# A change to a kernel

A Trainium2 kernel in raw Bass for eight cores. Each change is traced through the code before it is run; then its result is given, and at the end why.

## The inputs

From the reference program:

~~~python
D_MODEL = 1024
BATCH = 8
SEQ = 4096
DEPTH = 1
HEAD_DIM = 64
A_HEADS = D_MODEL // (2 * HEAD_DIM)
A_KV_HEADS = max(1, A_HEADS // 4)
A_WINDOW = 128
B_HEADS = D_MODEL // (2 * HEAD_DIM)
B_PATTERNS = ((128, 1), (512, 4), (2048, 16))
BLOCK = 128
ROPE_THETA = 10000.0
EPS = 1e-6
NEG = -1e30
A_WIDTH = A_HEADS * HEAD_DIM
A_KV_WIDTH = A_KV_HEADS * HEAD_DIM
B_WIDTH = B_HEADS * HEAD_DIM
MIX_WIDTH = A_WIDTH + B_WIDTH
IN_SPLITS = (A_WIDTH, A_KV_WIDTH, A_KV_WIDTH, A_WIDTH, B_WIDTH, B_WIDTH, B_WIDTH, B_WIDTH)
IN_WIDTH = sum(IN_SPLITS)
def setup_inputs(seed: int = 0) -> dict:
    key = jax.random.key(seed)
    ks = jax.random.split(key, 10)
    f32 = jnp.float32
    x = jax.random.normal(ks[0], (BATCH, SEQ, D_MODEL), f32)
    norm_gain = 1.0 + 0.1 * jax.random.normal(ks[1], (DEPTH, D_MODEL), f32)
    w_in = jax.random.normal(ks[2], (DEPTH, D_MODEL, IN_WIDTH), f32) * D_MODEL ** -0.5
    q_norm_a = 1.0 + 0.1 * jax.random.normal(ks[3], (DEPTH, HEAD_DIM), f32)
    k_norm_a = 1.0 + 0.1 * jax.random.normal(ks[4], (DEPTH, HEAD_DIM), f32)
    sinks_a = 0.5 * jax.random.normal(ks[5], (DEPTH, A_HEADS), f32)
    q_norm_b = 1.0 + 0.1 * jax.random.normal(ks[6], (DEPTH, HEAD_DIM), f32)
    k_norm_b = 1.0 + 0.1 * jax.random.normal(ks[7], (DEPTH, HEAD_DIM), f32)
    w_out = jax.random.normal(ks[8], (DEPTH, MIX_WIDTH, D_MODEL), f32) * MIX_WIDTH ** -0.5
    return {"x": x, "norm_gain": norm_gain, "w_in": w_in,
            "q_norm_a": q_norm_a, "k_norm_a": k_norm_a, "sinks_a": sinks_a,
            "q_norm_b": q_norm_b, "k_norm_b": k_norm_b, "w_out": w_out}
~~~

## The kernel

This version passes the check below. Parts that the changes do not touch are left out, as marked.

~~~python
import math
import numpy as np
import ml_dtypes
import concourse.bass as bass
import concourse.mybir as mybir
from collections import namedtuple
from contextlib import ExitStack
from concourse.bass_utils import run_bass_kernel_spmd
F32 = mybir.dt.float32
BF16 = mybir.dt.bfloat16
AF = mybir.ActivationFunctionType
ALU = mybir.AluOpType
S = 4096
D = 1024
E_IN = 3328
NCORES = 8
EPS = 1e-6
TB = 512
NTB = S // TB
NR, NA, NJJ = 4, 4, 32
C_QA, C_KA, C_VA, C_GA, C_QB, C_KB, C_VB, C_GB = 0, 512, 640, 768, 1280, 1792, 2304, 2816
QA, QB, KB = ([(_c + 128 * _i, _g, _k, _t + _i) for _i in range(4)]
              for _c, _g, _k, _t in ((C_QA, 0, "q", 0), (C_QB, 2, "q", 4), (C_KB, 3, "k", 1)))
# ... lines 24 to 44 stand in the diff
    x = dt("x", [S, D], F32, "ExternalInput")
    w_in = dt("w_in", [D, E_IN], F32, "ExternalInput")
    w_out = dt("w_out", [D, D], F32, "ExternalInput")
    gain_b = dt("gain_b", [128, D], F32, "ExternalInput")
    gvec = dt("gvec", [128, 4], F32, "ExternalInput")
    sinks_rep = dt("sinks_rep", [128, 4], F32, "ExternalInput")
    cosT = dt("cosT", [128, S], F32, "ExternalInput")
    sinT = dt("sinT", [128, S], F32, "ExternalInput")
    masks = dt("masks", [NMASK, 128, 2, 512], BF16, "ExternalInput")
    bones = dt("bones", [128, 128], BF16, "ExternalInput")
    rmat = dt("rmat", [128, 128], BF16, "ExternalInput")
    ident = dt("ident", [128, 128], BF16, "ExternalInput")
    out = dt("out", [S, D], F32, "ExternalOutput")
    QTs = dt("QTs", [8, 128, S], BF16, "Internal")
    KTs = dt("KTs", [5, 128, S], BF16, "Internal")
    GTs = dt("GTs", [8, 128, S], BF16, "Internal")
    VAs = dt("VAs", [S, 128], BF16, "Internal")
    VBs = dt("VBs", [S, 4, 128], BF16, "Internal")
    MTs = dt("MTs", [8, 128, S // 2], BF16, "Internal")
    with ExitStack() as ctx:
        sem = lambda n: ctx.enter_context(nc.semaphore(n))
        sems = lambda n, k: [sem(f"{n}{i}") for i in range(k)]
        sb = lambda n, s, d: ctx.enter_context(nc.sbuf_tensor(n, s, d))
# ... lines 68 to 76 left out
        d_wo = sem("d_wo")
        P = project(nc, sem, sems, dict(x=x, w_in=w_in, gain_b=gain_b, gvec=gvec, cosT=cosT, sinT=sinT, bones=bones,
                                        rmat=rmat, ident=ident, QTs=QTs, KTs=KTs, GTs=GTs, VAs=VAs, VBs=VBs), PB)
        A = attend(nc, sem, sems, dict(masks=masks, sinks_rep=sinks_rep, w_out=w_out, QTs=QTs, KTs=KTs, GTs=GTs,
                                       VAs=VAs, VBs=VBs, MTs=MTs), AB, P, d_wo)
        O = output(nc, sem, sems, dict(x=x, MTs=MTs, out=out), OB, A, d_wo)
        def tensor(e):
            P["tensor"](e)
            A["tensor"](e)
            O["tensor"](e)
        def scalar(e):
            P["scalar"](e)
            A["scalar"](e)
            O["scalar"](e)
        def vector(e):
            P["vector"](e)
            A["vector"](e)
            O["vector"](e)
        def gpsimd(e):
            P["gpsimd"](e)
            A["gpsimd"](e)
        def sync(e):
            P["sync"](e, lambda: A["sync"](e, True))
            A["sync"](e, False)
            O["sync"](e)
        with nc.Block() as block:
            block.tensor(tensor)
            block.scalar(scalar)
            block.vector(vector)
# ... lines 106 to 112 stand in the diff
        tr_ps = [c0.enter_context(nc.psum_tensor(f"tr_ps{i}", [128, 8, 128], BF16)) for i in range(4)]
    ps = lambda n, s: c1.enter_context(nc.psum_tensor(n, s, F32))
    return dict(
        w16=sb("w16", [128, 8, E_IN], BF16), gainb=sb("gainb", [128, D], F32), gv=sb("gv", [128, 4], F32),
        bones_sb=sb("bones_sb", [128, 128], BF16), rmat_sb=sb("rmat_sb", [128, 128], BF16),
        ident_sb=sb("ident_sb", [128, 128], BF16),
# ... lines 119 to 125 stand in the diff
        rinv=[sb(f"rinv{i}", [128, TB], F32) for i in range(NCH)], ta=[sb(f"ta{i}", [128, TB], F32) for i in range(NCH)],
        tb=[sb(f"tb{i}", [128, TB], F32) for i in range(NCH)], tc=[sb(f"tc{i}", [128, TB], F32) for i in range(NCH)],
# ... lines 128 to 134 stand in the diff
    w16, gainb, gv, bones_sb, rmat_sb, ident_sb = (B[n] for n in ("w16", "gainb", "gv", "bones_sb", "rmat_sb", "ident_sb"))
    xt, xs16, junk16, ss, rstd, xsT = (B[n] for n in ("xt", "xs16", "junk16", "ss", "rstd", "xsT"))
    cosb, sinb, sq16, qc16, rinv, ta, tb, tc = (B[n] for n in ("cosb", "sinb", "sq16", "qc16", "rinv", "ta", "tb", "tc"))
    o16, kp16, g16, vst, vast = (B[n] for n in ("o16", "kp16", "g16", "vst", "vast"))
    tr_ps, pj_ps, ms_ps, rot_ps = (B[n] for n in ("tr_ps", "pj_ps", "ms_ps", "rot_ps"))
# ... lines 140 to 156 stand in the diff
        if k >= NSO:
            if is_q(k - NSO):
                e.wait_ge(d_o16[k % NSO], 16 * qs_of_slot(k - NSO))
            else:
                e.wait_ge(s_kp, ks_upto(k - NSO))
    def wait_pj_free(e, g):
        if g < NPJ:
# ... lines 164 to 183 stand in the diff
            e.dma_start(out=xt[k % NXT][32 * a:32 * a + 32, :], in_=xv[k // 4][k % 4][a]).then_inc(d_xt[k % NXT], 16)
    def stored(e, n):
        for s in range(NSO):
            e.wait_ge(d_o16[s], 16 * sum(is_q(k) for k in range(s, n * NQK, NSO)))
        for s in range(NKP):
# ... lines 189 to 196 stand in the diff
            wait_pj_free(e, g)
            wait_xsT(e, n)
# ... lines 199 to 205 stand in the diff
            e.wait_ge(s_sq, k + 1)
            if k >= 2:
                e.wait_ge(s_lnv, k - 1)
            e.matmul(ms_ps[k % 2][:], lhsT=bones_sb[:], rhs=sq16[k % NCH][:], start=True, stop=True).then_inc(s_ms, 1)
            e.wait_ge(s_qc, k + 1)
            if k >= 2:
                e.wait_ge(s_tb, k - 1)
            e.matmul(rot_ps[k % 2][:], lhsT=rmat_sb[:], rhs=qc16[k % NCH][:], start=True, stop=True).then_inc(s_rot, 1)
        def project_vb(n, g, j):
            wait_pj_free(e, g)
            if n == 0:
# ... lines 217 to 231 stand in the diff
            e.wait_ge(s_xs16, j + 1)
            for c in range(8):
                i = e.transpose(out=tr_ps[j][:, c, :], in_=xs16[j][:, c * 128:(c + 1) * 128], identity=ident_sb[:])
            i.then_inc(s_tr, 1)
        for g, (n, kind, i) in enumerate(GROUPS):
            if kind == "qk":
                project_fm(n, g, QK[i][0])
            elif kind == "vb":
# ... lines 240 to 249 stand in the diff
            if k >= 1:
                e.wait_ge(s_ss, k)
            e.activation(out=junk16[:], in_=xt[k % NXT][:], func=AF.Square, accum_out=ss[:, k:k + 1]).then_inc(s_ss, 1)
        def rms(k0, k1):
            e.wait_ge(s_ss, k1)
            e.activation(out=rstd[:, k0:k1], in_=ss[:, k0:k1], func=AF.Ln, scale=1.0 / D, bias=EPS).then_inc(s_ln, k1 - k0)
# ... lines 256 to 262 stand in the diff
                e.wait_ge(d_const, 3 * 16)
            if k >= NCH:
                e.wait_ge(s_ms, k - NCH + 1)
            e.activation(out=sq16[cs][:], in_=pj(g)[:], func=AF.Square).then_inc(s_sq, 1)
            if k >= NCH:
                e.wait_ge(s_rot, k - NCH + 1)
# ... lines 269 to 276 stand in the diff
                e.wait_ge(s_o16, k - NCH + 1)
# ... lines 278 to 297 stand in the diff
            load_x_tile(e, k)
        for j in range(4):
            squares(j)
# ... lines 301 to 340 stand in the diff
                e.wait_ge(d_cs[n % 2], 32 * (n // 2 + 1))
            if k >= NCH:
# ... lines 343 to 367 stand in the diff
                e.wait_ge(d_vast, 16 * n)
            e.tensor_copy(out=vast[:], in_=pj(g)[:].rearrange("p (j e) -> p j e", j=4)).then_inc(s_va, 1)
# ... lines 370 to 400 stand in the diff
            cs = k % NCH
            e.wait_ge(s_ta, k + 1)
            e.wait_ge(s_tb, k + 1)
            if k >= NCH:
                e.wait_ge(s_o16, k - NCH + 1)
            e.tensor_tensor(out=tc[cs][:], in0=ta[cs][:], in1=tb[cs][:], op=ALU.add).then_inc(s_tc, 1)
        def to_token_order(k):
            x = ks_upto(k) - 1
            e.wait_ge(s_o16, k + 1)
            if x >= NKP:
                e.wait_ge(d_kp[x % NKP], 16 * (x // NKP))
# ... lines 412 to 425 stand in the diff
        vav = T["VAs"].rearrange("(n j a r) e -> n a j r e", j=NJJ, a=NA, r=NR)
        def load_x(k):
            if k >= NXT:
                e.wait_ge(s_xs16, k - NXT + 1)
# ... lines 430 to 440 stand in the diff
                e.dma_start(out=T["QTs"][QK[i][3]][:, cols], in_=o16[k % NSO][:]).then_inc(d_o16[k % NSO], 16)
            else:
                x = ks_upto(k) - 1
# ... lines 444 to 492 stand in the diff
NMASK = 6
LAG, NP = 3, 6
NWIN, NU = 2, 16
Job = namedtuple("Job", "u w c dil n r half mask col0 group first last")
Group = namedtuple("Group", "u w c kind n r last fin")
def make_jobs():
    jobs, groups = [], []
    for u in range(NU):
        w, c = u // 8, u % 8
        plans = []
        if c >= 4:
            for r in range(NR):
                plans.append(("res", 0, r, [(16, 0, r, h, M_B16, 0) for h in range(2)] if w else [(16, 0, r, 0, M_B16F, 0)]))
        for n in range(4 * w, 4 * w + 4):
            m1 = M_A1 if c < 4 else M_B1
            work = [(1, n, 0, h, m1, 128 if n == 0 and h == 0 else 0) for h in range(2)]
            if c >= 4:
                work += [(4, n, 0, h, M_B4, 0) for h in range(2)] if n else [(4, n, 0, 0, M_B4F, 0)]
            plans.append(("tok", n, 0, work))
        for kind, n, r, work in plans:
            for i, (dil, jn, jr, half, mask, col0) in enumerate(work):
                jobs.append(Job(u, w, c, dil, jn, jr, half, mask, col0, len(groups), i == 0, i == len(work) - 1))
            fin = sum(g.kind == "tok" for g in groups)
            groups.append(Group(u, w, c, kind, n, r, len(jobs) - 1, fin))
    return jobs, groups
JOBS, GROUPS_OUT = make_jobs()
NJ = len(JOBS)
ENDS = {g.last: i for i, g in enumerate(GROUPS_OUT)}
NFIN = sum(g.kind == "tok" for g in GROUPS_OUT)
UEND = [1 + max(k for k, j in enumerate(JOBS) if j.u == u) for u in range(NU)]
FEND = [4 * (u + 1) for u in range(NU)]
def attention_buffers(nc, ctx, E):
    sb = lambda n, s, d: ctx.enter_context(nc.sbuf_tensor(n, s, d))
    W = S // NWIN
    B = dict(E)
    B["Pb"] = [sb(f"Pb{i}", [128, 2, 512], BF16) for i in range(NP)]
    B["tot"] = [sb(f"tot{i}", [128, 2, TB], F32) for i in range(2)]
    B["Rt"] = [sb(f"Rt{i}", [128, TB], F32) for i in range(2)]
    B["M1"] = [sb(f"M1_{i}", [128, TB], F32) for i in range(2)]
    B["Mx"] = [sb(f"Mx{i}", [128, TB], BF16) for i in range(2)]
# ... lines 533 to 546 left out
def attend(nc, sem, sems, T, B, P, d_wo):
# ... lines 548 to 551 left out
    d_c2, d_mb = sem("d_c2"), sem("d_mb")
    d_q, d_k, d_g, d_mx = sems("d_q", 2), sems("d_k", 2), sems("d_g", 2), sems("d_mx", 2)
    d_v1, d_v4, d_v16 = sems("d_v1", 2), sems("d_v4", 2), sems("d_v16", 2)
    s_sink, s_ones = sem("s_sink"), sem("s_ones")
    s_st, s_exp, s_mask, s_pv = sem("s_st"), sem("s_exp"), sem("s_mask"), sem("s_pv")
    s_read = sem("s_read")
    s_ln, s_rec, s_m1, s_mg = sem("s_ln"), sem("s_rec"), sem("s_m1"), sem("s_mg")
# ... lines 559 to 567 left out
    def tensor(e):
        def scores(k):
            J = JOBS[k]
            sl, st = J.u % 2, st_ps[k % 2]
            if k == 0:
                e.wait_ge(P["s_g16"], 8 * NTB)
# ... lines 574 to 580 left out
            def qk(t0, queries, col, width):
                for h in range(2):
                    p = slice(64 * h, 64 * h + 64)
                    i = e.matmul(st[:, h, col:col + width], lhsT=Kc[sl][p, t0:t0 + 127 * J.dil + 1:J.dil],
# ... lines 585 to 587 left out
            if J.dil == 1:
                def run(kb, qb, m, col):
                    return qk(TB * J.n + 128 * kb, lambda t: tokens(t)[:, nq, :, 8 * qb:8 * (qb + m)], col, 128 * m)
# ... lines 591 to 595 left out
            elif J.dil == 4:
                def res(n, r, col):
                    return qk(TB * n + r, lambda t: quarter(t)[:, nq, r, :], col, 128)
# ... lines 599 to 605 left out
            else:
                def res16(w, a, col):
                    return qk(W * w + 4 * a + J.r, lambda t: tokens(t)[:, :, 4 * J.r + a, :], col, 128)
# ... lines 609 to 616 left out
        def values(k):
# ... lines 618 to 627 left out
            if k == 0:
                e.wait_ge(s_ones, 1)
                e.wait_ge(P["s_lnv"], NTB * NQK)
                e.wait_ge(P["s_tb"], NTB * NQK)
                e.wait_ge(P["s_va"], NTB)
            if J.first:
                wait_banks_free(e, J.group)
            def pv(v, col, width, at):
                begin = J.first and col == J.col0
                for t in range(2):
                    for h in range(2):
                        p = slice(64 * h, 64 * h + 64)
                        i = e.matmul(at(ol[p, t, :]), lhsT=ones_sb[:] if t else v[h], rhs=pb[:, h, col:col + width],
                                     start=begin, stop=J.last and col + width == 512, skip_group_check=True)
# ... lines 642 to 647 left out
            if J.dil == 1:
                def run(kb, qb, m, col):
                    tile = heads(V1[sl][:, 4 * (J.n - 4 * J.w) + kb + 1, :])
                    return pv(tile, col, 128 * m,
# ... lines 652 to 657 left out
            elif J.dil == 4:
                def res(n, r, col):
                    tile = heads(V4[sl][:, r, n - 4 * J.w + 1, :])
                    return pv(tile, col, 128, lambda t: t[:, 128 * r:128 * r + 128])
# ... lines 662 to 668 left out
            else:
                def res16(w, a, col):
                    tile = heads(V16[sl][:, 4 * a + J.r, w, :])
                    return pv(tile, col, 128,
# ... lines 673 to 688 left out
    def scalar(e):
# ... lines 690 to 698 left out
        def reciprocal(g):
            G = GROUPS_OUT[g]
# ... lines 701 to 703 left out
            if G.c < 4:
                e.wait_ge(s_pv, G.last + 1)
                e.activation(out=Rt[f % 2][:], in_=ol_ps[g % 2][:, 1, :], func=AF.Ln,
                             bias=sinkb[:, G.c:G.c + 1]).then_inc(s_ln, 1)
# ... lines 708 to 712 left out
        for k in range(NJ + LAG + 3):
# ... lines 714 to 716 left out
            if g is not None and GROUPS_OUT[g].kind == "tok" and GROUPS_OUT[g].c >= 4:
# ... lines 718 to 721 left out
    def vector(e):
# ... lines 723 to 732 left out
        def keep_residues(g):
            G = GROUPS_OUT[g]
# ... lines 735 to 740 left out
        def add_residues(g):
            G = GROUPS_OUT[g]
# ... lines 743 to 747 left out
            e.tensor_tensor(out=tot[f % 2][:], in0=ol_ps[g % 2][:], in1=acc[:, :, TB * nq:TB * nq + TB],
                            op=ALU.add).then_inc(s_read, 1)
        def divide(g):
            G = GROUPS_OUT[g]
# ... lines 752 to 757 left out
        for k in range(NJ + LAG + 4):
            if k < NJ:
                mask(k)
            g = ended(k, 3)
            if g is not None and GROUPS_OUT[g].kind == "tok" and GROUPS_OUT[g].c >= 4:
                divide(g)
            g = ended(k, 1)
            if g is not None and GROUPS_OUT[g].c < 4:
                divide(g)
            g = ended(k, 0)
            if g is not None and GROUPS_OUT[g].kind == "res":
                keep_residues(g)
            elif g is not None and GROUPS_OUT[g].c >= 4:
                add_residues(g)
    def gpsimd(e):
        e.memset(ones_sb[:], 1.0).then_inc(s_ones, 1)
        wo_view = T["w_out"].rearrange("(c p) e -> p c e", p=128)
        for G in GROUPS_OUT:
            if G.kind == "res":
                continue
# ... lines 778 to 784 stand in the diff
            e.wait_ge(d_g[G.u % 2], 16 * (G.u // 2 + 1))
            if G.w == 0:
                if f >= 2:
                    e.wait_ge(d_mx[b], 16 * (f // 2))
                e.tensor_tensor(out=Mx[b][:], in0=M1[b][:], in1=Gc[G.u % 2][:, TB * nq:TB * nq + TB], op=ALU.mult).then_inc(s_mg, 1)
                e.wait_ge(s_mg, f + 1)
                e.dma_start(out=T["MTs"][G.c][:, TB * G.n:TB * G.n + TB], in_=Mx[b][:]).then_inc(d_mx[b], 16)
            else:
                e.tensor_tensor(out=mixw[:, G.c, TB * nq:TB * nq + TB], in0=M1[b][:], in1=Gc[G.u % 2][:, TB * nq:TB * nq + TB],
                                op=ALU.mult).then_inc(s_mg, 1)
        for b in range(2):
            e.wait_ge(d_mx[b], 16 * (NFIN // 4))
    def mixed(e, n):
        f = FEND[8 * (n // 4) + 6] + n % 4
        if n < NTB // 2:
            e.wait_ge(d_mx[f % 2], 16 * (f // 2 + 1))
        else:
# ... lines 802 to 807 left out
    def sync(e, first):
        v_rows = lambda m: T["VBs"][:, m - 1, :] if m else T["VAs"]
        def load_keys_and_queries(u):
# ... lines 811 to 813 left out
            k0 = 0 if w == 0 or c >= 4 else W - TB
            ks = slice(k0, W * (w + 1))
            if c < 4:
                src = T["KTs"][0][64 * (c // 2):64 * (c // 2) + 64, ks]
                e.dma_start(out=Kc[sl][0:64, ks], in_=src).then_inc(d_k[sl], 16)
                e.dma_start(out=Kc[sl][64:128, ks], in_=src).then_inc(d_k[sl], 16)
            else:
                e.dma_start(out=Kc[sl][:, ks], in_=T["KTs"][c - 3][:, ks]).then_inc(d_k[sl], 16)
            e.dma_start(out=Qc[sl][:], in_=T["QTs"][c][:, W * w:W * w + W]).then_inc(d_q[sl], 16)
        def load_values(u):
# ... lines 824 to 831 left out
                    e.dma_start(out=V16[sl][:, r, 0:w + 1, :], in_=keys[r]).then_inc(d_v16[sl], 16)
            e.dma_start(out=V1[sl][:, 17 - n1:, :],
                        in_=v_rows(m)[t1:W * (w + 1), :].rearrange("(b i) e -> i b e", i=128)).then_inc(d_v1[sl], 16)
            if c >= 4:
                t4, n4 = (W - TB, 5) if w else (0, 4)
                keys = v_rows(m)[t4:W * (w + 1), :].rearrange("(b i r) e -> r i b e", i=128, r=4)
                for r in range(4):
                    e.dma_start(out=V4[sl][:, r, 5 - n4:, :], in_=keys[r]).then_inc(d_v4[sl], 16)
        def load_gates(u):
            if u >= 2:
                e.wait_ge(s_mg, FEND[u - 2])
            e.dma_start(out=Gc[u % 2][:], in_=T["GTs"][u % 8][:, W * (u // 8):W * (u // 8) + W]).then_inc(d_g[u % 2], 16)
        if first:
            P["stored"](e, NTB // 2)
            e.dma_start(out=mask_a[:], in_=T["masks"][M_A1]).then_inc(d_c2, 16)
            e.dma_start(out=sinkb[:], in_=T["sinks_rep"]).then_inc(d_c2, 16)
            load_keys_and_queries(0)
# ... lines 849 to 855 stand in the diff
            load_gates(u)
            if u == 1:
                P["stored"](e, NTB)
                e.dma_start(out=mask_b[:], in_=T["masks"][1:].rearrange("m p h f -> p m h f")).then_inc(d_mb, 16)
    return dict(tensor=tensor, scalar=scalar, vector=vector, gpsimd=gpsimd, sync=sync, mixed=mixed, done=done)
def output_buffers(nc, ctx):
    sb = lambda n, s, d: ctx.enter_context(nc.sbuf_tensor(n, s, d))
    return dict(mt=[sb(f"mt{i}", [128, 8, TB], BF16) for i in range(2)],
                x3=[sb(f"x3_{i}", [128, D], F32) for i in range(NX)])
NX = 4
def output(nc, sem, sems, T, B, A, d_wo):
    NT = 4 * NTB
    mt, x3, wo16, mixw = B["mt"], B["x3"], B["wo16"], B["mixw"]
    o3 = [B["acc"][:].rearrange("p t (i d) -> p (t i) d", d=D)[:, i, :] for i in range(4)]
    op_ps = B["st_ps"] + B["ol_ps"]
    d_mt, d_x3, d_o3 = sems("d_mt", 2), sems("d_x3", NX), sems("d_o3", 4)
    s_op, s_o3 = sem("s_op"), sem("s_o3")
    def tensor(e):
        e.wait_ge(d_wo, 8 * 16)
        for k in range(NT):
            n, j, pb = k // 4, k % 4, op_ps[k % 4]
            if n < NTB // 2:
# ... lines 878 to 880 left out
            rows = mt[n % 2][:, :, j * 128:(j + 1) * 128] if n < NTB // 2 else mixw[:, :, (4 * (n - NTB // 2) + j) * 128:][:, :, :128]
# ... lines 882 to 890 left out
    def vector(e):
        for k in range(NT):
# ... lines 893 to 896 left out
            e.tensor_tensor(out=o3[k % 4].rearrange("p (t d) -> p t d", t=2), in0=op_ps[k % 4][:],
                            in1=x3[k % NX][:].rearrange("p (t d) -> p t d", t=2), op=ALU.add).then_inc(s_o3, 1)
    def scalar(e):
        ov = T["out"].rearrange("(n j a r) d -> n r a j d", j=NJJ, a=NA, r=NR)
# ... lines 901 to 906 left out
    def sync(e):
        xv = T["x"].rearrange("(n j a r) d -> n r a j d", j=NJJ, a=NA, r=NR)
        mt_view = T["MTs"].rearrange("c p t -> p c t")
        def load_mt(n):
# ... lines 911 to 913 left out
            e.dma_start(out=mt[n % 2][:], in_=mt_view[:, :, n * TB:(n + 1) * TB]).then_inc(d_mt[n % 2], 16)
        def load_x(k):
            if k >= NX:
                e.wait_ge(s_o3, k - NX + 1)
            for a in range(NA):
                e.dma_start(out=x3[k % NX][32 * a:32 * a + 32, :], in_=xv[k // 4][k % 4][a]).then_inc(d_x3[k % NX], 16)
        load_mt(0)
        for k in range(NX):
            load_x(k)
        for n in range(NTB):
            if n + 1 < NTB // 2:
                load_mt(n + 1)
            for j in range(4):
                k = n * 4 + j
                if k + NX < NT:
                    load_x(k + NX)
    return dict(tensor=tensor, scalar=scalar, vector=vector, sync=sync)
_NC_CACHE = {}
def token_order():
    n, r, a, j = np.meshgrid(np.arange(NTB), np.arange(NR), np.arange(NA), np.arange(NJJ), indexing="ij")
    return (TB * n + 16 * j + 4 * a + r).reshape(-1)
def _consts():
# ... lines 936 to 942 left out
    cosT = np.ascontiguousarray(cos[:, idx].T)
    sinT = np.ascontiguousarray(sin[:, idx].T)
    bf = ml_dtypes.bfloat16
    tok = token_order().reshape(NTB, NR * NA, NJJ)
# ... lines 947 to 972 left out
def kernel(x, norm_gain, w_in, q_norm_a, k_norm_a, sinks_a, q_norm_b, k_norm_b, w_out):
# ... lines 974 to 982 left out
    sinks_rep = np.ascontiguousarray(np.repeat(f32(sinks_a).reshape(4, 2).T, 64, axis=0))
# ... lines 984 to 988 left out
~~~

## The check

Each version is built for the chip and then run in the instruction-level simulator with its race detector on. The run must end, and the outputs must be finite and agree with the reference within bounds. A version can fail by a data race, a semaphore race, a deadlock, NaN or inf, wrong values, a read of memory that it has not written, or a refusal by the build. The simulator fills memory that was never written with NaN and refuses most reads of bytes that still belong to an earlier tile.

## Change 1, to the kernel above

~~~diff
--- before.py
+++ after.py
@@ -24,21 +24,72 @@
 QK = [(C_KA, 1, "k", 0), QA[0], QA[1], KB[0], QA[2], QA[3], KB[1], QB[0], QB[1], KB[2], QB[2], KB[3], QB[3]]
 NQK = len(QK)
 GATE = [C_GA + 128 * i for i in range(4)] + [C_GB + 128 * i for i in range(4)]
-WCOLS = [512, 0, 1792, 256, 1280, 2048, 1536, 2304, 2560, 768, 1024, 2816, 3072]
+WCOLS = [512, 0, 1792, 768, 256, 1280, 1024, 2304, 2560, 2048, 2816, 1536, 3072]
 def wblock(col):
     return next(i for i, a in enumerate(WCOLS) if a <= col < a + 256)
 V_AFTER = {2: 0, 5: 1, 8: 2, 12: 3}
-GROUPS = []
-for _n in range(NTB):
-    for _i in range(NQK):
-        GROUPS.append((_n, "qk", _i))
-        if _n and _i in V_AFTER:
-            GROUPS.append((_n, "vb", V_AFTER[_i]))
-    if _n == 0:
-        GROUPS += [(_n, "vb", _j) for _j in range(4)]
-    GROUPS.append((_n, "va", 0))
-    GROUPS += [(_n, "gate", _i) for _i in range(8)]
-NG = len(GROUPS) // NTB
+def make_groups():
+    groups = []
+    add = lambda n, kind, *which: groups.extend((n, kind, i) for i in which)
+    add(0, "qk", 0, 1, 2)
+    for j in range(4):
+        add(0, "qk", 3 + j)
+        add(1, "turn", j)
+        if j < 2:
+            add(0, "gate", j)
+    add(1, "qk", 0, 1, 2)
+    add(1, "gate", 0, 1)
+    add(1, "qk", 3, 4)
+    add(0, "qk", 7)
+    add(1, "qk", 5, 6)
+    add(0, "qk", 8)
+    add(1, "qk", 7, 8)
+    for n in range(2):
+        add(n, "gate", 2, 3)
+    for i in range(2):
+        add(i, "va", 0)
+        add(0, "vb", 2 * i)
+        add(0, "qk", 9 + i)
+        add(0, "vb", 2 * i + 1)
+        add(1, "qk", 9 + i)
+    for n in range(2):
+        add(n, "gate", 4, 5)
+    for i in range(2):
+        add(1, "vb", 2 * i)
+        add(0, "qk", 11 + i)
+        add(1, "vb", 2 * i + 1)
+        add(1, "qk", 11 + i)
+    for n in range(2):
+        add(n, "gate", 6, 7)
+    for n in range(2, NTB):
+        for i in range(NQK):
+            add(n, "qk", i)
+            if i in V_AFTER:
+                add(n, "vb", V_AFTER[i])
+        add(n, "va", 0)
+        add(n, "gate", *range(8))
+    return groups
+GROUPS = make_groups()
+NG = len(GROUPS)
+of_kind = lambda kind: [(_n, _i) for _n, _kind, _i in GROUPS if _kind == kind]
+CHUNKS, VTILES, GATES = of_kind("qk"), of_kind("vb"), of_kind("gate")
+CHAIN, VTILE, GATED = ({_x: _k for _k, _x in enumerate(_list)} for _list in (CHUNKS, VTILES, GATES))
+TURNED = {_i: _g for _g, (_n, _kind, _i) in enumerate(GROUPS) if _kind == "turn"}
+GEND = [1 + max(_g for _g in range(NG) if GROUPS[_g][0] == _n) for _n in range(NTB)]
+FIRST_CHUNK = [0, 0] + [_n * NQK for _n in range(2, NTB)]
+LAST_CHUNKS = [2 * NQK - 1] + [(_n + 1) * NQK - 1 for _n in range(2, NTB)]
+def chunks_beside(lag):
+    beside, left = [], []
+    for n, kind, i in GROUPS:
+        now = []
+        if kind == "qk":
+            left.append(CHAIN[n, i])
+            now = left[:-lag]
+        elif kind == "gate":
+            now = left
+        left = left[len(now):]
+        beside.append(now)
+    return beside
 def build_nc():
     nc = bass.Bass("TRN2", target_bir_lowering=False)
     dt = lambda name, shape, dtype, kind: nc.dram_tensor(name, shape, dtype, kind=kind).ap()
@@ -106,7 +157,7 @@
             block.gpsimd(gpsimd)
             block.sync(sync)
     return nc
-NXT, NCH, NSO, NSG, NPJ, NKP = 4, 5, 6, 4, 4, 2
+NXT, NXB, NCH, NSO, NSG, NVS, NPJ, NKP = 4, 3, 5, 6, 4, 4, 4, 2
 def projection_buffers(nc, c1):
     sb = lambda n, s, d: c1.enter_context(nc.sbuf_tensor(n, s, d))
     with ExitStack() as c0:
@@ -119,7 +170,7 @@
         xt=[sb(f"xt{i}", [128, D], F32) for i in range(NXT)],
         xs16=[sb(f"xs16_{i}", [128, D], BF16) for i in range(4)],
         junk16=sb("junk16", [128, D], BF16), ss=sb("ss", [128, 32], F32), rstd=sb("rstd", [128, 32], F32),
-        xsT=[sb(f"xsT{i}", [128, 8, TB], BF16) for i in range(2)],
+        xsT=[sb(f"xsT{i}", [128, 8, TB], BF16) for i in range(NXB)],
         cosb=[sb(f"cosb{i}", [128, TB], F32) for i in range(2)], sinb=[sb(f"sinb{i}", [128, TB], F32) for i in range(2)],
         sq16=[sb(f"sq16_{i}", [128, TB], BF16) for i in range(NCH)],
         qc16=[sb(f"qc16_{i}", [128, TB], BF16) for i in range(NCH)],
@@ -128,7 +179,7 @@
         o16=[sb(f"o16_{i}", [128, TB], BF16) for i in range(NSO)],
         kp16=[sb(f"kp16_{i}", [128, TB], BF16) for i in range(NKP)],
         g16=[sb(f"g16_{i}", [128, TB], BF16) for i in range(NSG)],
-        vst=[sb(f"vst{i}", [128, 4, 128], BF16) for i in range(2)], vast=sb("vast", [128, 4, 128], BF16),
+        vst=[sb(f"vst{i}", [128, 4, 128], BF16) for i in range(NVS)], vast=sb("vast", [128, 4, 128], BF16),
         tr_ps=tr_ps, pj_ps=[ps(f"pj_ps{i}", [128, TB]) for i in range(NPJ)],
         ms_ps=[ps(f"ms_ps{i}", [128, TB]) for i in range(2)], rot_ps=[ps(f"rot_ps{i}", [128, TB]) for i in range(2)])
 def project(nc, sem, sems, T, B):
@@ -140,17 +191,16 @@
     d_w, d_ident, d_gain = sems("d_w", len(WCOLS)), sem("d_ident"), sem("d_gain")
     d_xt, d_cs = sems("d_xt", NXT), sems("d_cs", 2)
     d_const = sem("d_const")
-    d_o16, d_kp, d_g16, d_vst = sems("d_o16", NSO), sems("d_kp", NKP), sems("d_g16", NSG), sems("d_vst", 2)
-    d_vast, d_xsT = sem("d_vast"), sems("d_xsT", 2)
+    d_o16, d_kp, d_g16, d_vst = sems("d_o16", NSO), sems("d_kp", NKP), sems("d_g16", NSG), sems("d_vst", NVS)
+    d_vast, d_xsT = sem("d_vast"), sems("d_xsT", NXB)
     s_ss, s_ln, s_rs, s_xs16 = sem("s_ss"), sem("s_lnss"), sem("s_rstd"), sem("s_xs16")
     s_pj, s_ms, s_rot = sem("s_pj"), sem("s_ms"), sem("s_rot")
     s_sq, s_qc, s_lnv, s_rinv = sem("s_sq"), sem("s_qc"), sem("s_lnv"), sem("s_rinv")
     s_ta, s_tb, s_tc, s_o16, s_kp = sem("s_ta"), sem("s_tb"), sem("s_tc"), sem("s_o16"), sem("s_kp")
     s_g16, s_vb, s_va = sem("s_g16"), sem("s_vb"), sem("s_va")
-    s_tr, s_x0 = sem("s_tr"), sem("s_x0")
-    def chain(n, i):
-        return n * NQK + i
-    is_q = lambda k: QK[k % NQK][2] == "q"
+    s_tr, s_x0, s_x1v, s_x1s = sem("s_tr"), sem("s_x0"), sem("s_x1v"), sem("s_x1s")
+    is_q = lambda k: QK[CHUNKS[k][1]][2] == "q"
+    position = lambda n, i: CHAIN[n, i] - FIRST_CHUNK[n]
     qs_of_slot = lambda k: sum(is_q(x) for x in range(k % NSO, k + 1, NSO))
     ks_upto = lambda k: sum(not is_q(x) for x in range(k + 1))
     def wait_o16_free(e, k):
@@ -164,20 +214,27 @@
             return
         n, kind, i = GROUPS[g - NPJ]
         if kind == "qk":
-            e.wait_ge(s_ta, chain(n, i) + 1)
+            e.wait_ge(s_ta, CHAIN[n, i] + 1)
         elif kind == "vb":
-            e.wait_ge(s_vb, n * 4 + i + 1)
+            e.wait_ge(s_vb, VTILE[n, i] + 1)
         elif kind == "va":
             e.wait_ge(s_va, n + 1)
+        elif kind == "turn":
+            e.wait_ge(s_x1s if i % 2 else s_x1v, i // 2 + 1)
         else:
-            e.wait_ge(s_g16, n * 8 + i + 1)
+            e.wait_ge(s_g16, GATED[n, i] + 1)
     def pj(g):
         return pj_ps[g % NPJ]
     def wait_xsT(e, n):
         if n == 0:
             e.wait_ge(s_x0, 4)
+        elif n == 1:
+            e.wait_ge(s_x1v, 2)
+            e.wait_ge(s_x1s, 2)
         else:
-            e.wait_ge(d_xsT[n % 2], 64 * ((n + 1) // 2))
+            wait_turned(e, n)
+    def wait_turned(e, n):
+        e.wait_ge(d_xsT[n % NXB], 64 * len(range(n, 1, -NXB)))
     def load_x_tile(e, k):
         xv = T["x"].rearrange("(n j a r) d -> n r a j d", j=NJJ, a=NA, r=NR)
         for a in range(NA):
@@ -189,8 +246,8 @@
             e.wait_ge(d_kp[s], 16 * len(range(s, ks_upto(n * NQK - 1), NKP)))
         for s in range(NSG):
             e.wait_ge(d_g16[s], 16 * len(range(s, n * 8, NSG)))
-        for s in range(2):
-            e.wait_ge(d_vst[s], 16 * 2 * n)
+        for s in range(NVS):
+            e.wait_ge(d_vst[s], 16 * len(range(s, n * 4, NVS)))
         e.wait_ge(d_vast, 16 * n)
     def tensor(e):
         def project_fm(n, g, col):
@@ -199,7 +256,7 @@
             if n == 0:
                 e.wait_ge(d_w[wblock(col)], 16)
             for dc in range(8):
-                i = e.matmul(pj(g)[:], lhsT=w16[:, dc, col:col + 128], rhs=xsT[n % 2][:, dc, :],
+                i = e.matmul(pj(g)[:], lhsT=w16[:, dc, col:col + 128], rhs=xsT[n % NXB][:, dc, :],
                              start=(dc == 0), stop=(dc == 7))
             i.then_inc(s_pj, 1)
         def norm_and_rotate(k):
@@ -217,15 +274,21 @@
                 e.wait_ge(d_w[wblock(C_VB)], 16)
                 e.wait_ge(d_w[wblock(C_VB + 256)], 16)
             for dc in range(8):
-                i = e.matmul(pj(g)[:], lhsT=xsT[n % 2][:, dc, j * 128:(j + 1) * 128], rhs=w16[:, dc, C_VB:C_VB + 512],
+                i = e.matmul(pj(g)[:], lhsT=xsT[n % NXB][:, dc, j * 128:(j + 1) * 128], rhs=w16[:, dc, C_VB:C_VB + 512],
                              start=(dc == 0), stop=(dc == 7))
             i.then_inc(s_pj, 1)
         def project_va(n, g):
             wait_pj_free(e, g)
             for j in range(4):
                 for dc in range(8):
-                    i = e.matmul(pj(g)[:, 128 * j:128 * j + 128], lhsT=xsT[n % 2][:, dc, j * 128:(j + 1) * 128],
+                    i = e.matmul(pj(g)[:, 128 * j:128 * j + 128], lhsT=xsT[n % NXB][:, dc, j * 128:(j + 1) * 128],
                                  rhs=w16[:, dc, C_VA:C_VA + 128], start=(dc == 0), stop=(dc == 7))
+            i.then_inc(s_pj, 1)
+        def turn_x(g, j):
+            wait_pj_free(e, g)
+            e.wait_ge(s_xs16, 4 + j + 1)
+            for c in range(8):
+                i = e.transpose(out=tr_ps[g % NPJ][:, c, :], in_=xs16[j][:, c * 128:(c + 1) * 128], identity=ident_sb[:])
             i.then_inc(s_pj, 1)
         e.wait_ge(d_ident, 16)
         for j in range(4):
@@ -240,10 +303,12 @@
                 project_vb(n, g, i)
             elif kind == "va":
                 project_va(n, g)
+            elif kind == "turn":
+                turn_x(g, i)
             else:
                 project_fm(n, g, GATE[i])
             if g and GROUPS[g - 1][1] == "qk":
-                norm_and_rotate(chain(n, GROUPS[g - 1][2]))
+                norm_and_rotate(CHAIN[GROUPS[g - 1][0], GROUPS[g - 1][2]])
     def scalar(e):
         def squares(k):
             e.wait_ge(d_xt[k % NXT], 64 * (k // NXT + 1))
@@ -256,7 +321,7 @@
             e.wait_ge(s_ln, k1)
             e.activation(out=rstd[:, k0:k1], in_=rstd[:, k0:k1], func=AF.Exp, scale=-0.5).then_inc(s_rs, k1 - k0)
         def square_and_copy(n, g, i):
-            k = chain(n, i)
+            k = CHAIN[n, i]
             cs = k % NCH
             e.wait_ge(s_pj, g + 1)
             if k == 0:
@@ -269,8 +334,7 @@
             gc = QK[i][1]
             e.activation(out=qc16[cs][:], in_=pj(g)[:], func=AF.Identity,
                          scale=gv[:, gc:gc + 1]).then_inc(s_qc, 1)
-        def inverse_norm(n, i):
-            k = chain(n, i)
+        def inverse_norm(k):
             cs = k % NCH
             e.wait_ge(s_ms, k + 1)
             if k >= NCH:
@@ -278,20 +342,23 @@
             e.activation(out=rinv[cs][:], in_=ms_ps[k % 2][:], func=AF.Ln, bias=EPS).then_inc(s_lnv, 1)
             e.wait_ge(s_lnv, k + 1)
             e.activation(out=rinv[cs][:], in_=rinv[cs][:], func=AF.Exp, scale=-0.5,
-                         bias=(-math.log(8.0) if QK[i][2] == "q" else 0.0)).then_inc(s_rinv, 1)
-        def gate(n, g, gi):
-            s = gi % NSG
+                         bias=(-math.log(8.0) if is_q(k) else 0.0)).then_inc(s_rinv, 1)
+        def gate(g, x):
+            s = x % NSG
             e.wait_ge(s_pj, g + 1)
-            if n * 8 + gi >= NSG:
-                e.wait_ge(d_g16[s], 16 * ((n * 8 + gi) // NSG))
+            if x >= NSG:
+                e.wait_ge(d_g16[s], 16 * (x // NSG))
             e.activation(out=g16[s][:], in_=pj(g)[:], func=AF.Silu).then_inc(s_g16, 1)
-        def store_gate(n, gi):
-            s = gi % NSG
-            e.wait_ge(s_g16, n * 8 + gi + 1)
-            e.dma_start(out=T["GTs"][gi][:, n * TB:(n + 1) * TB], in_=g16[s][:]).then_inc(d_g16[s], 16)
+        def store_gate(x):
+            n, gi = GATES[x]
+            e.wait_ge(s_g16, x + 1)
+            e.dma_start(out=T["GTs"][gi][:, n * TB:(n + 1) * TB], in_=g16[x % NSG][:]).then_inc(d_g16[x % NSG], 16)
         def keep_turned(j):
             e.wait_ge(s_tr, j + 1)
             e.activation(out=xsT[0][:, :, j * 128:(j + 1) * 128], in_=tr_ps[j][:], func=AF.Copy).then_inc(s_x0, 1)
+        def keep_second(g, j):
+            e.wait_ge(s_pj, g + 1)
+            e.activation(out=xsT[1][:, :, j * 128:(j + 1) * 128], in_=tr_ps[g % NPJ][:], func=AF.Copy).then_inc(s_x1s, 1)
         e.dma_start(out=ident_sb[:], in_=T["ident"]).then_inc(d_ident, 16)
         e.dma_start(out=gainb[:], in_=T["gain_b"]).then_inc(d_gain, 16)
         for k in (2, 3):
@@ -301,40 +368,48 @@
             rms(j, j + 1)
         for j in (2, 3):
             keep_turned(j)
+        beside = chunks_beside(2)
         for g, (n, kind, i) in enumerate(GROUPS):
+            if kind == "qk" and i == 0 and 1 < n < NTB - 1:
+                rms(4 * (n + 1), 4 * (n + 2))
+            for k in beside[g]:
+                inverse_norm(k)
             if kind == "qk":
-                if i == (12 if n == 0 else 0) and n + 1 < NTB:
-                    rms(4 * (n + 1), 4 * (n + 2))
-                if i >= 2:
-                    inverse_norm(n, i - 2)
                 square_and_copy(n, g, i)
-                if n == 0 and 8 <= i < 12:
-                    squares(i - 4)
+                p = position(n, i)
+                if n < 2 and 1 <= p < 5:
+                    squares(4 + p - 1)
+                    rms(4 + p - 1, 4 + p)
+                if n < 2 and 16 <= p < 20:
+                    squares(8 + p - 16)
+                if n < 2 and p == 20:
+                    rms(8, 12)
+            elif kind == "turn" and i % 2:
+                keep_second(g, i)
             elif kind == "gate":
-                if i == 0:
-                    inverse_norm(n, NQK - 2)
-                    inverse_norm(n, NQK - 1)
-                gate(n, g, i)
-                if i >= 1:
-                    store_gate(n, i - 1)
-                if i == 7:
-                    store_gate(n, 7)
-                if n + 2 < NTB and i >= 4:
+                x = GATED[n, i]
+                gate(g, x)
+                if x:
+                    store_gate(x - 1)
+                if 1 <= n < NTB - 2 and i >= 4:
                     squares(4 * (n + 2) + i - 4)
+        store_gate(len(GATES) - 1)
     def vector(e):
         def scale_x(k):
             e.wait_ge(s_rs, k + 1)
             if k >= 4:
                 if k < 8:
                     e.wait_ge(s_tr, k - 3)
+                elif k < 12:
+                    e.wait_ge(s_pj, TURNED[k - 8] + 1)
                 else:
-                    e.wait_ge(d_xsT[(k // 4 - 1) % 2], 64 * (k // 8))
+                    wait_turned(e, k // 4 - 1)
             if k == 0:
                 e.wait_ge(d_gain, 16)
             e.scalar_tensor_tensor(out=xs16[k % 4][:], in0=xt[k % NXT][:], scalar=rstd[:, k:k + 1], in1=gainb[:],
                                    op0=ALU.mult, op1=ALU.mult).then_inc(s_xs16, 1)
         def rotate_cos(n, g, i):
-            k = chain(n, i)
+            k = CHAIN[n, i]
             cs, gc = k % NCH, QK[i][1]
             e.wait_ge(s_qc, k + 1)
             if i == 0:
@@ -343,25 +418,24 @@
                 e.wait_ge(s_tc, k - NCH + 1)
             e.scalar_tensor_tensor(out=ta[cs][:], in0=pj(g)[:], scalar=gv[:, gc:gc + 1], in1=cosb[n % 2][:],
                                    op0=ALU.mult, op1=ALU.mult).then_inc(s_ta, 1)
-        def rotate_sin(n, i):
-            k = chain(n, i)
+        def rotate_sin(k):
+            n = CHUNKS[k][0]
             e.wait_ge(s_rot, k + 1)
             if k >= NCH:
                 e.wait_ge(s_tc, k - NCH + 1)
             e.tensor_tensor(out=tb[k % NCH][:], in0=rot_ps[k % 2][:], in1=sinb[n % 2][:], op=ALU.mult).then_inc(s_tb, 1)
-        def normalise(n, i):
-            k = chain(n, i)
+        def normalise(k):
             e.wait_ge(s_tc, k + 1)
             e.wait_ge(s_rinv, k + 1)
             wait_o16_free(e, k)
             e.tensor_tensor(out=o16[k % NSO][:], in0=tc[k % NCH][:], in1=rinv[k % NCH][:],
                             op=ALU.mult).then_inc(s_o16, 1)
         def copy_vb(n, g, j):
-            k = n * 4 + j
+            k = VTILE[n, j]
             e.wait_ge(s_pj, g + 1)
-            if k >= 2:
-                e.wait_ge(d_vst[k % 2], 16 * (k // 2))
-            e.tensor_copy(out=vst[k % 2][:], in_=pj(g)[:].rearrange("p (m e) -> p m e", m=4)).then_inc(s_vb, 1)
+            if k >= NVS:
+                e.wait_ge(d_vst[k % NVS], 16 * (k // NVS))
+            e.tensor_copy(out=vst[k % NVS][:], in_=pj(g)[:].rearrange("p (m e) -> p m e", m=4)).then_inc(s_vb, 1)
         def copy_va(n, g):
             e.wait_ge(s_pj, g + 1)
             if n >= 1:
@@ -370,31 +444,37 @@
         def keep_turned(j):
             e.wait_ge(s_tr, j + 1)
             e.tensor_copy(out=xsT[0][:, :, j * 128:(j + 1) * 128], in_=tr_ps[j][:]).then_inc(s_x0, 1)
+        def keep_second(g, j):
+            e.wait_ge(s_pj, g + 1)
+            e.tensor_copy(out=xsT[1][:, :, j * 128:(j + 1) * 128], in_=tr_ps[g % NPJ][:]).then_inc(s_x1v, 1)
         scale_x(0)
         scale_x(1)
         keep_turned(0)
         scale_x(2)
         keep_turned(1)
         scale_x(3)
+        beside = chunks_beside(3)
         for g, (n, kind, i) in enumerate(GROUPS):
-            after_chunk = g and GROUPS[g - 1][1] == "qk"
             if kind == "vb":
                 copy_vb(n, g, i)
-                if n == 0:
-                    scale_x(4 + i)
-            if after_chunk:
-                rotate_sin(n, GROUPS[g - 1][2])
+            elif kind == "va":
+                copy_va(n, g)
+            elif kind == "turn" and i % 2 == 0:
+                keep_second(g, i)
+            if g and GROUPS[g - 1][1] == "qk":
+                rotate_sin(CHAIN[GROUPS[g - 1][0], GROUPS[g - 1][2]])
             if kind == "qk":
                 rotate_cos(n, g, i)
-                if i >= 3:
-                    normalise(n, i - 3)
-                if 0 < n < NTB - 1 and i in (1, 3, 5, 7):
+            for k in beside[g]:
+                normalise(k)
+            if kind == "qk":
+                p = position(n, i)
+                if n < 2 and 2 <= p < 6:
+                    scale_x(4 + p - 2)
+                elif n < 2 and 20 <= p < 24:
+                    scale_x(8 + p - 20)
+                elif 1 < n < NTB - 1 and i in (1, 3, 5, 7):
                     scale_x(4 * (n + 1) + i // 2)
-            elif kind == "va":
-                copy_va(n, g)
-            elif kind == "gate" and i == 0:
-                for x in range(NQK - 3, NQK):
-                    normalise(n, x)
     def gpsimd(e):
         w_view = T["w_in"].rearrange("(c p) e -> p c e", p=128)
         def add(k):
@@ -412,14 +492,14 @@
             e.tensor_copy(out=kp16[x % NKP][:].rearrange("p (j a r) -> p r a j", a=NA, r=NR),
                           in_=o16[k % NSO][:].rearrange("p (r a j) -> p r a j", a=NA, r=NR)).then_inc(s_kp, 1)
         for b, c in enumerate(WCOLS):
-            if b == 1:
-                e.wait_ge(d_xt[1], 64)
+            if b < 2:
+                e.wait_ge(d_xt[b], 64)
             e.dma_start(out=w16[:, :, c:c + 256], in_=w_view[:, :, c:c + 256]).then_inc(d_w[b], 16)
         for k in range(NTB * NQK):
             add(k)
-            i = k % NQK
-            for x in range(k - 4, k + 1) if i == NQK - 1 else (k - 4,):
-                if i >= 4 and not is_q(x):
+            p = position(*CHUNKS[k])
+            for x in range(k - 4, k + 1) if k in LAST_CHUNKS else (k - 4,):
+                if p >= 4 and not is_q(x):
                     to_token_order(x)
     def sync(e, load_first_pair):
         vbv = T["VBs"].rearrange("(n j a r) m e -> n r a j m e", j=NJJ, a=NA, r=NR)
@@ -430,11 +510,11 @@
             load_x_tile(e, k)
         def load_tables(n):
             if n >= 2:
-                e.wait_ge(s_tb, (n - 1) * NQK)
+                e.wait_ge(s_tb, CHAIN[n - 2, NQK - 1] + 1)
             e.dma_start(out=cosb[n % 2][:], in_=T["cosT"][:, n * TB:(n + 1) * TB]).then_inc(d_cs[n % 2], 16)
             e.dma_start(out=sinb[n % 2][:], in_=T["sinT"][:, n * TB:(n + 1) * TB]).then_inc(d_cs[n % 2], 16)
-        def store_qk(n, i):
-            k = chain(n, i)
+        def store_qk(k):
+            n, i = CHUNKS[k]
             cols = slice(n * TB, (n + 1) * TB)
             if is_q(k):
                 e.wait_ge(s_o16, k + 1)
@@ -444,49 +524,52 @@
                 e.wait_ge(s_kp, x + 1)
                 e.dma_start(out=T["KTs"][QK[i][3]][:, cols], in_=kp16[x % NKP][:]).then_inc(d_kp[x % NKP], 16)
         def store_vb(n, j):
-            k = n * 4 + j
+            k = VTILE[n, j]
             e.wait_ge(s_vb, k + 1)
-            e.dma_start(out=vbv[n][j], in_=vst[k % 2][:]).then_inc(d_vst[k % 2], 16)
+            e.dma_start(out=vbv[n][j], in_=vst[k % NVS][:]).then_inc(d_vst[k % NVS], 16)
         def store_va(n):
             e.wait_ge(s_va, n + 1)
             e.dma_start(out=vav[n], in_=vast[:]).then_inc(d_vast, 16)
         def turn_x(k):
             n, j = k // 4, k % 4
             e.wait_ge(s_xs16, k + 1)
-            if n >= 2 and j == 0:
-                e.wait_ge(s_pj, (n - 1) * NG)
-            e.dma_start_transpose(out=xsT[n % 2][:, :, j * 128:(j + 1) * 128], in_=xs16[k % 4][:]).then_inc(d_xsT[n % 2], 16)
+            if n >= NXB and j == 0:
+                e.wait_ge(s_pj, GEND[n - NXB])
+            e.dma_start_transpose(out=xsT[n % NXB][:, :, j * 128:(j + 1) * 128], in_=xs16[k % 4][:]).then_inc(d_xsT[n % NXB], 16)
         for k in range(2):
             load_x(k)
         for dst, src in ((gv, "gvec"), (bones_sb, "bones"), (rmat_sb, "rmat")):
             e.dma_start(out=dst[:], in_=T[src]).then_inc(d_const, 16)
+        e.wait_ge(d_xt[1], 64)
         load_tables(0)
-        for n, kind, i in GROUPS:
+        for k in range(4, 8):
+            load_x(k)
+        load_tables(1)
+        beside = chunks_beside(5)
+        for g, (n, kind, i) in enumerate(GROUPS):
+            if kind == "qk" and i == 0 and 1 < n < NTB - 1:
+                load_tables(n + 1)
+            for k in beside[g]:
+                store_qk(k)
             if kind == "qk":
-                if i == (6 if n == 0 else 0) and n + 1 < NTB:
-                    load_tables(n + 1)
-                if i >= 5:
-                    store_qk(n, i - 5)
-                if n == 0 and 3 <= i < 7:
-                    e.wait_ge(d_w[2 + i - 3], 16)
-                    load_x(4 + i - 3)
-                if 0 < n < NTB - 1 and i in (3, 5, 7, 9):
+                p = position(n, i)
+                if n < 2 and 12 <= p < 16:
+                    load_x(8 + p - 12)
+                if n < 2 and 21 <= p < 25:
+                    turn_x(8 + p - 21)
+                    load_x(12 + p - 21)
+                if n == 1 and i == NQK - 1:
+                    load_tables(2)
+                if 1 < n < NTB - 1 and i in (3, 5, 7, 9):
                     turn_x(4 * (n + 1) + (i - 3) // 2)
                     if n + 2 < NTB:
                         load_x(4 * (n + 2) + (i - 3) // 2)
             elif kind == "vb":
                 store_vb(n, i)
-                if n == 0:
-                    turn_x(4 + i)
-                    load_x(8 + i)
             elif kind == "va":
                 store_va(n)
-            elif kind == "gate":
-                if i == 0:
-                    for x in range(NQK - 5, NQK):
-                        store_qk(n, x)
-                    if n == NTB - 2:
-                        load_first_pair()
+            elif kind == "gate" and i == 0 and n == NTB - 2:
+                load_first_pair()
     return dict(tensor=tensor, scalar=scalar, vector=vector, gpsimd=gpsimd, sync=sync, stored=stored,
                 s_pj=s_pj, s_g16=s_g16, s_lnv=s_lnv, s_tb=s_tb, s_va=s_va)
 M_A1, M_B1, M_B4, M_B4F, M_B16, M_B16F = range(6)
@@ -778,7 +861,7 @@
             f, b, nq = G.fin, G.fin % 2, G.n - 4 * G.w
             if f == 8:
                 P["stored"](e, NTB)
-                e.wait_ge(P["s_pj"], NG * NTB)
+                e.wait_ge(P["s_pj"], NG)
             if 8 <= f < 16:
                 e.dma_start(out=wo16[:, f - 8, :], in_=wo_view[:, f - 8, :]).then_inc(d_wo, 16)
             e.wait_ge(s_m1, f + 1)
@@ -849,7 +932,7 @@
             load_values(0)
             load_gates(0)
             return
-        e.wait_ge(P["s_pj"], NG * NTB)
+        e.wait_ge(P["s_pj"], NG)
         for u in range(1, NU):
             load_keys_and_queries(u)
             load_values(u)
~~~

### Trace

1. The diff, in order.
- `make_groups` interleaves tiles 0 and 1; adds "turn" groups, `CHAIN`/`VTILE`/`GATED`, `GEND`, `LAST_CHUNKS` and `chunks_beside(lag)`. `WCOLS` is reordered.
- `NXB`=3 `xsT` buffers and `NVS`=4 `vst` buffers; `d_xsT`, `d_vst` resized; new `s_x1v`, `s_x1s`.
- Waits in `wait_pj_free`, `wait_xsT`, `stored` follow the new numbering.
- Tensor: `turn_x` transposes tile 1 into `tr_ps[g % NPJ]`.
- Scalar: `beside` drives `inverse_norm`; `squares`/`rms` move to positions p; `keep_second`.
- Vector: `beside` lag 3 for `normalise`; `scale_x` moves; `keep_second`.
- Gpsimd: `d_xt` waits on b<2; conversion of K chunks is tied to p and `LAST_CHUNKS`.
- Sync: loads, `turn_x` and `store_qk` move, with `beside` lag 5.
- `NG` is now the total, used in two later waits.

2. Groups by hand. g0-2 qk(0,0..2); g3 qk(0,3), g4 turn0, g5 gate; g6 qk(0,4), g7 turn1, g8 gate; g9 qk, g10 turn2, g11 qk, g12 turn3; g13-15 qk(1,0..2); g16-17 gates; g18-25 qk (1,3),(1,4),(0,7),(1,5),(1,6),(0,8),(1,7),(1,8); g26-29 gates; g30 va0, g31 vb, g32 qk(0,9), g33 vb, g34 qk(1,9), g35 va1, g36 vb, g37 qk(0,10), g38 vb, g39 qk(1,10); g40,41 gate(0,4),(0,5); g42,43 gate(1,4),(1,5); g44 vb(1,0), g45 qk(0,11), g46 vb, g47 qk(1,11), g48 vb, g49 qk(0,12), g50 vb, g51 qk(1,12); g52-55 gates.
Chain numbers: (0,0..6)=0..6, (1,0..2)=7..9, then 10..17 for g18-25, 18=(0,9), 19=(1,9), 20=(0,10), 21=(1,10), 22=(0,11), 23=(1,11), 24, 25. K chunks (QK indices 0, 3, 6, 9, 11): 0, 3, 6, 7, 10, 14, 18, 19, 22, 23.

3. Does a turn overwrite a live bank? `turn_x` at g4 first runs `wait_pj_free`, which waits `s_ta` ≥ 1 for g0. The reuse at g8 waits `s_x1v` ≥ 1, at g11 `s_x1s` ≥ 1, at g14 `s_x1v` ≥ 2, at g16 `s_x1s` ≥ 2. Each counter has a single incrementing engine, so each count names its copy.

4. Is `xs16` safe? `scale_x(4..7)` waits `s_tr` 1..4; `scale_x(8..11)` waits `s_pj` ≥ `TURNED[k-8]+1`; `scale_x(12)` waits `wait_turned(2)`, that is `d_xsT[2]` ≥ 64. The Trainium skill says that only the full count of DMA increments shows that data landed, and 64 is the full count of four DMAs. No overlap here.

5. `xsT[n % 3]`: the first reuse is tile 3 in slot 0, after `s_pj` ≥ `GEND[0]`=54 (gate(0,7) is g53). The counts are 64 for n=2,3,4 and 128 for n=5. These agree with the DMAs issued.

6. Can the tensor and scalar queues stall each other? `norm_and_rotate(k)` needs `s_lnv` ≥ k-1; `left[:-2]` puts `inverse_norm(k-2)` before the square of chunk k. At a gate `inverse_norm(k)` needs `s_ms`, issued after that gate's matmuls, which do not need the gate's activation. That chain progresses.

7. Now sync's `beside` lag 5. At a gate `now = left`, so every pending chunk is stored there. `store_qk` of a K chunk does `e.wait_ge(s_kp, x + 1)`. `s_kp` comes from `to_token_order`, which gpsimd runs for `(k - 4,)` after `add(k)`, and for the whole tail only when `k in LAST_CHUNKS` (25, 38, ...). So at a gate among tiles 0 and 1, sync waits for a chunk up to four ahead. Question: does any engine need sync before that chunk?

8. g5: stores 0..3. Store 3 needs `add(7)`, hence g13. On the way, `normalise(7)` needs store 1, which is issued once `add(4)` has run and chunk 0 is converted. Loads 4..7 and tables 0 and 1 were issued before the loop. So sync comes free.
g16: store 7 needs `add(11)` (g19). Scalar's first load from the loop is `squares(8)` at p=16 (g24), and `load_x(8)` is at p=12 (g20). Free again.
g23 (p=15): store 10 needs `add(14)` (g22), then `load_x(11)`; `squares(11)` is at p=19 (g34). Fine.
g26: store 14 needs `add(18)`, g32. By then scalar has needed loads 8 to 10 only, and vector's copies at g30 and g31 take fresh buffers. Sync goes on to `store_va(0)`, which `copy_va(1)` at g35 awaits. It also passes.

9. g39 (p=21): sync runs `turn_x(8)` and `load_x(12)`. g40 is a gate: left = [18, 19, 20, 21], so `store_qk(18)` waits `s_kp` ≥ 7, the seventh K chunk (0, 3, 6, 7, 10, 14, 18). Gpsimd converts 18 only after `add(22)`. `add(22)` follows `s_ta` ≥ 23, from `rotate_cos` of chunk 22 at g45. That waits `s_qc` ≥ 23, from scalar's `square_and_copy` at g45.

10. Scalar before g45: at g42 gate(1,4), `squares(4 * (n + 2) + i - 4)` = `squares(12)`, already loaded. At g43 gate(1,5) it is `squares(13)`, which waits `d_xt[1]` ≥ 64*4 = 256, from loads 1, 5, 9 and 13. Load 13 comes from `load_x(12 + p - 21)` at p=22, which is sync's g45, behind `store_qk(18)` at g40. No other line issues load 13: loads 8..11 are at p 12..15, and later tiles start at 16.

11. The cycle: sync at g40 waits for gpsimd's conversion of 18; gpsimd waits for vector's `rotate_cos(22)`; vector waits for scalar's copy at g45; scalar waits at g43 for load 13; load 13 stands behind sync's wait. All are in-order streams (the Trainium skill gives ScalarE, VectorE and GpSimdE strict FIFO queues), so timing cannot open it. Could 18 be converted earlier? For k=18..21 the tuple holds only 14..17, so no.

12. Remaining places, briefly. `stored` with `NVS` counts n*4/4 per slot. For n ≥ 2 the gate tails come after `LAST_CHUNKS`, so their stores do not wait on a later chunk. The growth in space is one 8 KiB `xsT` and two 1 KiB `vst` per partition; the total cannot be formed from the printed lines.

13. Weighing: no race or unwritten read was found before g40. The cycle of steps 9 to 11 is met on every schedule, so the forecast is that the run stops in a deadlock during tiles 0 and 1.

Verdict before the run: it deadlocks (chance of passing: 4 in 100).

### Result

The version deadlocked.

~~~text
DeadlockException: Deadlock detected!
simulate(): machine quiescent with 5 timeline(s) still parked — deadlock:
  Core 0: DVE waits for ACT, ACT waits for SP, SP waits for PL, PL waits for DVE.
  Core 0: DVE is stuck at I-12038 (EventSemaphore, just before kernel.py:419): s_qc (Sem151) is 22 and must be >= 23. ACT I-9440 (Activation, kernel.py:335) would add 1, but comes 7 instructions after I-9433, where ACT is stuck; 81 more instructions would add to it.
  Core 0: ACT is stuck at I-9433 (EventSemaphore, just before kernel.py:317): d_xt1 (Sem117) is 192 and must be >= 256. SP I-15198 (DMACopy, kernel.py:241) would add 16, but comes 13 instructions after I-15185, where SP is stuck; 19 more instructions would add to it.
  Core 0: SP is stuck at I-15185 (EventSemaphore, just before kernel.py:525): s_kp (Sem158) is 6 and must be >= 7. PL I-14333 (TensorCopy, kernel.py:492) would add 1, but comes 6 instructions after I-14327, where PL is stuck; 33 more instructions would add to it.
  Core 0: PL is stuck at I-14327 (EventSemaphore, just before kernel.py:486): s_ta (Sem154) is 22 and must be >= 23. DVE I-12040 (TensorScalarPtr, kernel.py:419) would add 1, but comes 2 instructions after I-12038, where DVE is stuck; 81 more instructions would add to it.
  Core 0: PE is stuck at I-760 (EventSemaphore, just before kernel.py:266): s_sq (Sem150) is 22 and must be >= 23. ACT I-9438 (Activation, kernel.py:331) would add 1, but comes 5 instructions after I-9433, where ACT is stuck; 81 more instructions would add to it.
~~~

## Trying a fix

Steps 9 to 11 found this cycle: `s_kp` 6 of 7 is chunk 18's conversion, `s_ta` and `s_qc` 22 of 23 are chunk 22, and `d_xt1` 192 of 256 is load 13, awaited by `squares(13)`. Tile 3's squares have to follow chunk 22.

~~~diff
--- before.py
+++ after.py
@@ -392,5 +392,8 @@
                 if x:
                     store_gate(x - 1)
-                if 1 <= n < NTB - 2 and i >= 4:
+                if n == 1 and i >= 6:
+                    squares(12 + 2 * (i - 6))
+                    squares(13 + 2 * (i - 6))
+                elif 1 < n < NTB - 2 and i >= 4:
                     squares(4 * (n + 2) + i - 4)
         store_gate(len(GATES) - 1)
~~~

Scalar now reaches chunks 22 to 25 without tile 3's loads, so chunks 18 and 19 are converted and sync issues loads 13 to 15. `squares(12)` to `squares(15)` run at g54 and g55, still in order and before `rms(12, 16)`. The last chunks' conversions hang on `add(25)`, which needs none of them. No buffer or count changes. The main risk is a fault at tile 2 or later that the stop hid. Chance of passing: 85 in 100.

The patched version passed the check.

The run confirms the repair in the simulator; the patched version was not run on a chip. It cures the fault: the wait cycle is gone. It gives up `squares(12)` and `squares(13)` beside g42 and g43. "Tile 3's squares have to follow chunk 22" is too wide: `squares(12)` awaited load 12, issued at g39. Another place is sync, with `load_x(13)` moved ahead of g40's stores; no run tested it.

## Why change 1 failed

The deciding rule is from the code: each stream executes its waits in program order, so a wait may not depend, through other streams, on a line behind it in its own stream. Before the change all of a tile's chunks preceded its gates, so the conversion of the tail had no later chunk to wait for when sync flushed its stores. A chip would hang likewise (not run).

The trace in hindsight. Steps 9 to 11 decided it, and the message bears out each link. Two steps hold a false clause. Step 8: "On the way, `normalise(7)` needs store 1". It is not on the way to `add(7)`, which needs `rotate_cos(7)` at g13 and `rotate_sin(7)` at g14, whereas `normalise(7)` comes at g16, after `normalise(5)` at g14 and `normalise(6)` at g15. Step 8 also dates each `add` by its `rotate_cos` alone; the `rotate_sin` it needs too comes one group later, at g14, g20, g23 and g33, and `copy_vb` at g33 also takes a fresh buffer. Step 8's conclusion stands. Step 6: "issued after that gate's matmuls" holds only where a chunk stands directly before the gate; at g5 and g8 a turn stands between, and `norm_and_rotate` follows that turn, ahead of the gate's matmuls. From tile 2 on a "vb" group stands there in the same way. Its conclusion stands too. Step 12's open space total is settled: the version built. The pass of the patched version also supports the closures of steps 3 to 6 in the simulator.

To carry over. When groups of two tiles are interleaved, list for each in-order engine what it waits on at each mid-sequence flush. Check that no count awaited there, such as that of a conversion delayed by a fixed number of chunks, needs through any other engine a line behind that flush, such as a load.
